# A change to a kernel

A Trainium2 kernel in raw Bass. Each change is traced through the code before it is run; then its result is given, and at the end why.

## The inputs

From the reference program:

~~~python
D_MODEL = 1024
BATCH = 1
SEQ = 512
DEPTH = 1
DEC_BATCH = 8
DEC_SEQ = 4
PAST_LEN = 4096
PAGE_SIZE = 128
N_HEADS_M = 4
HEAD_DIM_M = 256
D_MLSTM = N_HEADS_M * HEAD_DIM_M
MLSTM_CHUNK = 64
POOL_WINDOWS = (2, 4, 8, 16)
N_POOL_GROUPS = 4
POOL_GROUP_DIM = 128
D_POOL = N_POOL_GROUPS * POOL_GROUP_DIM
POOL_BUF = 15
N_EXPERTS = 16
N_EXPERT_GROUPS = 4
EXPERTS_PER_GROUP = N_EXPERTS // N_EXPERT_GROUPS
TOP_K = 2
D_EXPERT = 512
N_IN = 4 * D_MLSTM + 2 * N_HEADS_M + D_POOL + 2 * D_MODEL
ALPHA = (2 * DEPTH) ** 0.25
BETA = (8 * DEPTH) ** -0.25
LN_EPS = 1e-5
kernel_name = "xlstm_pool_moe_hybrid_step"
_drawn_inputs = setup_inputs
def setup_inputs(seed: int = 0) -> dict:
    key = jax.random.key(seed)
    ks = jax.random.split(key, 24)
    nrm = jax.random.normal
    H, dh = N_HEADS_M, HEAD_DIM_M
    forget_bias = jnp.linspace(3.0, 6.0, H)[None, :] + 0.1 * nrm(ks[7], (DEPTH, H))
    input_bias = 0.1 * nrm(ks[8], (DEPTH, H))
    return {
        "x_prompt": nrm(ks[0], (BATCH, SEQ, D_MODEL), jnp.float32),
        "x_sample": nrm(ks[1], (DEC_BATCH, DEC_SEQ, D_MODEL), jnp.float32),
        "state_C": nrm(ks[2], (DEPTH, DEC_BATCH, H, dh, dh), jnp.float32) * dh ** -0.5,
        "state_n": 0.5 * nrm(ks[3], (DEPTH, DEC_BATCH, H, dh), jnp.float32),
        "state_m": 0.5 * nrm(ks[4], (DEPTH, DEC_BATCH, H), jnp.float32),
        "state_pool": nrm(ks[5], (DEPTH, DEC_BATCH, POOL_BUF, D_POOL), jnp.float32),
        "w_in": nrm(ks[6], (DEPTH, D_MODEL, N_IN), jnp.float32) * D_MODEL ** -0.5,
        "b_gate": jnp.concatenate([input_bias, forget_bias], axis=-1).astype(jnp.float32),
        "hn_gain": 1.0 + 0.02 * nrm(ks[9], (DEPTH, H, dh), jnp.float32),
        "w_pool": nrm(ks[10], (DEPTH, N_POOL_GROUPS, POOL_GROUP_DIM, POOL_GROUP_DIM), jnp.float32) * POOL_GROUP_DIM ** -0.5,
        "pool_scale": 1.0 + 0.1 * nrm(ks[11], (DEPTH, D_POOL), jnp.float32),
        "w_proj_a": nrm(ks[12], (DEPTH, D_MLSTM, D_MODEL), jnp.float32) * D_MLSTM ** -0.5,
        "w_proj_b": nrm(ks[13], (DEPTH, D_POOL, D_MODEL), jnp.float32) * D_POOL ** -0.5,
        "w_out": nrm(ks[14], (DEPTH, D_MODEL, D_MODEL), jnp.float32) * (BETA * D_MODEL ** -0.5),
        "ln1_g": 1.0 + 0.02 * nrm(ks[15], (DEPTH, D_MODEL), jnp.float32),
        "ln1_b": 0.02 * nrm(ks[16], (DEPTH, D_MODEL), jnp.float32),
        "ln2_g": 1.0 + 0.02 * nrm(ks[17], (DEPTH, D_MODEL), jnp.float32),
        "ln2_b": 0.02 * nrm(ks[18], (DEPTH, D_MODEL), jnp.float32),
        "w_router": nrm(ks[19], (D_MODEL, N_EXPERTS), jnp.float32) * D_MODEL ** -0.5,
        "b_router": 0.01 * nrm(ks[20], (N_EXPERTS,), jnp.float32),
        "w_e_gate": nrm(ks[21], (DEPTH, N_EXPERTS, D_MODEL, D_EXPERT), jnp.float32) * D_MODEL ** -0.5,
        "w_e_up": nrm(ks[22], (DEPTH, N_EXPERTS, D_MODEL, D_EXPERT), jnp.float32) * D_MODEL ** -0.5,
        "w_e_down": nrm(ks[23], (DEPTH, N_EXPERTS, D_EXPERT, D_MODEL), jnp.float32) * (BETA * D_EXPERT ** -0.5),
    }
def setup_inputs(seed=0):
    import zlib
    import numpy as np
    out = dict(_drawn_inputs(seed))
    spreads = {}
    factors = {}
    for name, (base, spread) in spreads.items():
        noise = np.random.default_rng([zlib.crc32(name.encode()), seed]).standard_normal(out[name].shape)
        drawn = base * np.exp(spread * noise) if base else spread * noise
        out[name] = __import__('jax').numpy.asarray(drawn.astype(out[name].dtype))
    for name, factor in factors.items():
        out[name] = (out[name] * factor).astype(out[name].dtype)
    return out
~~~

## The kernel

This version passes the check below. Parts that the changes do not touch are left out, as marked.

~~~python
from contextlib import ExitStack
import concourse.bass as bass
from concourse import mybir
ALU = mybir.AluOpType
ACT = mybir.ActivationFunctionType
F32 = mybir.dt.float32
F32R = mybir.dt.float32r
BF16 = mybir.dt.bfloat16
I32 = mybir.dt.int32
U32 = mybir.dt.uint32
AX = mybir.AxisListType
P = 128
DM = 1024
SEQ, DB, DT = 512, 8, 4
NS = DB * DT
N = SEQ + NS
PT = SEQ // P
NT = PT + 1
HALF = N // 2
H, DH = 4, 256
# ... lines 21 to 23 left out
VW = DH + 2
# ... lines 25 to 28 left out
XTRA = 8
ROWS = [P] * PT + [NS]
CONST = {}
def _const_columns():
    at = 0
    for name, width in (("ident", P), ("causal", P), ("causal_s", NS), ("seq_of", DB * NS), ("head_sel", H * P),
# ... lines 35 to 40 left out
C_O, C_U, C_O3, C_GA0, C_PB, C_PA0, C_MIX, C_WO, C_MOE = 12, 15, 17, 18, 20, 22, 23, 32, 36
RAW_SLOTS, SPLIT_SLOTS, MOE_SLOTS, EXPERT_SLOTS = 3, 3, 6, 4
CHUNK = 2048
def _wide_order():
    order = [("X", i) for i in range(NT)] + [("G",)]
    def head(h):
        return [("Q", h, 0), ("Q", h, 1), ("K", h, 0), ("K", h, 1), ("V", h), ("W", h)]
# ... lines 48 to 59 left out
    return {unit: i for i, unit in enumerate(order)}
Z = _wide_order()
# ... lines 62 to 66 left out
H_PER_HEAD = 18
S_ROWS = NS // 4
# ... lines 69 to 82 left out
def build(nc, consts, x_prompt, x_sample, state_C, state_n, state_m, state_pool, w_in, b_gate, hn_gain, w_pool,
# ... lines 84 to 92 left out
    y_slots = nc.dram_tensor("y_slots", [(NE + XTRA) * P, DM], F32).ap()
# ... lines 94 to 126 left out
    sil = keep("sil", [H, NS + DB])
    col = keep("col", [P, 3, NT, H])
    sb40 = keep("sb40", [P, H, NS + DB])
# ... lines 130 to 134 left out
    nn = keep("nn", [NS, DH])
# ... lines 136 to 170 left out
    qt, kt, kw = lay(r1, r1 + 13568, ("qt", [P, 2, N], F32), ("kt", [P, 2, SEQ + P], F32), ("kw", [P, PT, DH], F32))
    ve, kwm, pb, ps_ = lay(r1 + 13568, r_moe, ("ve", [P, NT, VW], F32), ("kwm", [P, 2, DH], F32),
                           ("pb", [P, 1280], F32), ("ps_", [NS, NS], F32))
    bm, smk, qm, cp, cb, hh = lay(r_moe, end, ("bm", [P, H, N], F32), ("smk", [P, H, DB, NS], F32),
                                  ("qm", [P, 2, DB, NS], F32), ("cp", [P, 2, VW], F32),
                                  ("cb", [P, DB, 2, VW], F32), ("hh", [P, NT, DH], F32))
# ... lines 177 to 227 left out
    ya, ybk = lay(r_moe, end, ("ya", [P, NT, DM], F32), ("ybk", [P, NT, DM], F32))
    psum = ctx.enter_context(nc.psum_tensor("psum", [P, 8, 512], F32))
    def wide(j):
        return psum[:, 2 * (j % 2):2 * (j % 2) + 2, :]
    def narrow(j):
        return psum[:, 4 + j % 2, :]
    def halves(j):
        return wide(j)[:, :, 0:HALF]
# ... lines 236 to 244 left out
    z_done, t_done, h_done = sem("z_done"), sem("t_done"), sem("h_done")
    z_free = [sem("z_free0"), sem("z_free1")]
# ... lines 247 to 264 left out
    xt_done, xgh_ok, xgl_ok, w_used, sig_ok, hs_ok, hi_done, hth_ok, htl_ok, ya_ok, yd_ok, y_out = (
        sem(n) for n in ("xt_done", "xgh_ok", "xgl_ok", "w_used", "sig_ok", "hs_ok", "hi_done", "hth_ok",
                         "htl_ok", "ya_ok", "yd_ok", "y_out"))
    g_in = [sem("g_in0"), sem("g_in1")]
    ys_out = [sem("ys_out0"), sem("ys_out1")]
    oh2_ok, ix2_done, ix2_ok, held_ok = (sem(n) for n in ("oh2_ok", "ix2_done", "ix2_ok", "held_ok"))
    yg_in = [sem(f"yg_in{i}") for i in range(NT)]
    xal_ok, dve_tail = sem("xal_ok"), sem("dve_tail")
    fin_ok, v2_ok, r2_ok, c2_ok, n2_ok, g2_ok = (sem(n) for n in ("fin_ok", "v2_ok", "r2_ok", "c2_ok", "n2_ok", "g2_ok"))
    def z_room(eng, j):
        if j >= 2:
            eng.wait_ge(z_free[j % 2], j // 2)
    def z_evacuated(eng, j):
        eng.wait_ge(z_free[j % 2], j // 2 + 1)
# ... lines 279 to 295 left out
    def chunk_end(c):
        if c < C_O:
            return Z[(("Q", c // 3, 1), ("K", c // 3, 1), ("W", c // 3))[c % 3]]
        if c < C_U:
            return Z["O", 2 * (c - C_O) + 1]
        if c < C_O3:
            return Z["U", 2 * (c - C_U) + 1]
# ... lines 303 to 312 left out
    def dense_split_hi(eng, c):
        eng.wait_ge(raw_in[c % RAW_SLOTS], 16 * (c // RAW_SLOTS + 1))
        if c >= SPLIT_SLOTS:
            eng.wait_ge(z_done, chunk_end(c - SPLIT_SLOTS) + 1)
        nc.scalar.copy(split_hi[:, c % SPLIT_SLOTS, :], raw[:, c % RAW_SLOTS, :]).then_inc(w_hi, 1)
    def out_split_hi(eng):
        eng.wait_ge(raw_in[(C_WO + 3) % RAW_SLOTS], 16 * ((C_WO + 3) // RAW_SLOTS + 1))
        eng.wait_ge(w_lo, C_WO + 2)
        nc.scalar.copy(last_hi[:], raw[:, (C_WO + 3) % RAW_SLOTS, :]).then_inc(w_hi, 1)
# ... lines 322 to 326 left out
    def dense_split_lo(eng, c):
        eng.wait_ge(w_hi, c + 1)
        slot = c % SPLIT_SLOTS
        nc.vector.tensor_tensor(split_lo[:, slot, :], raw[:, c % RAW_SLOTS, :], split_hi[:, slot, :].bitcast(F32),
                                ALU.subtract).then_inc(w_lo, 1)
# ... lines 332 to 342 left out
    def _(sp):
# ... lines 344 to 351 left out
        def load_state(h):
            for dt in range(2):
                src = state_C[0][:, h, dt * P:(dt + 1) * P, :].rearrange("b p e -> p b e")
                sp.dma_start(cb[:, :, dt, 0:DH], src).then_inc(c_in, 16)
        def store_prompt_state(h):
            sp.wait_ge(cp_ok, h + 1)
            sp.dma_start(C_prompt[0, 0, h].rearrange("(t p) e -> p t e", p=P), cp[:, :, 0:DH]).then_inc(cp_out, 16)
        def store_sample_state(h):
            sp.wait_ge(c_upd, h + 1)
            for dt in range(2):
                sp.dma_start(C_sample[0][:, h, dt * P:(dt + 1) * P, :].rearrange("b p e -> p b e"),
                             cb[:, :, dt, 0:DH]).then_inc(c_out, 16)
        sp.dma_start(cst[:, 0:P], consts[:, 0:P]).then_inc(id_in, 16)
        for i in range(PT):
            sp.dma_start(xn[:, i, :], x_prompt[0, i * P:(i + 1) * P, :]).then_inc(x_in[i], 16)
        sp.dma_start(xn[0:NS, PT, :], x_sample.rearrange("b t d -> (b t) d")).then_inc(x_in[PT], 16)
# ... lines 368 to 373 left out
        for c in range(3, 6):
            load_chunk(c, win((c % 3) * DM + DH))
        def dense_chunk(c):
            if c < C_O:
                src = win((c % 3) * DM + (c // 3) * DH)
            elif c < C_U:
                src = win(3 * DM + 256 * (c - C_O))
            elif c < C_O3:
                src = win(u0 + 256 * (c - C_U))
# ... lines 383 to 426 left out
        sp.wait_ge(z_done, J_WO)
        sp.wait_ge(y_out, 32)
        for i in range(PT):
            sp.dma_start(x1[:, i, :], x_prompt[0, i * P:(i + 1) * P, :]).then_inc(x1in, 16)
        sp.dma_start(x1[0:NS, PT, :], x_sample.rearrange("b t d -> (b t) d")).then_inc(x1in, 16)
# ... lines 432 to 443 left out
        sp.wait_ge(mxl_ok, KT)
        sp.wait_ge(pool_out, 32)
        for n, (wt, half) in enumerate(((w_e_gate, 0), (w_e_gate, 1), (w_e_up, 0), (w_e_up, 1))):
            expert_chunk(n, None, wt, 0, half)
        for n in range(2):
            expert_chunk(4 + n, None, w_e_gate, 1, n)
        def store_rows():
            for i in range(NT):
                sp.wait_ge(x1_ok, i + 1)
                r = ROWS[i]
                sp.dma_start(x1_rows[i * P:i * P + r, :], x1[0:r, i, :]).then_inc(x1_out, 16)
        store_rows()
        sp.wait_ge(x1_out, 16 * NT)
        sp.dma_start(lng[:], ln2_g[0].partition_broadcast(P)).then_inc(ln_in, 16)
        sp.dma_start(lnb[:], ln2_b[0].partition_broadcast(P)).then_inc(ln_in, 16)
        with sp.Fori(1, NE - 1) as e:
            for j, (wt, half) in enumerate(((w_e_up, 0), (w_e_up, 1), (w_e_down, 0), (w_e_down, 1),
                                            (w_e_gate, 0), (w_e_gate, 1))):
                n = 6 + j
                expert_chunk(n % MOE_SLOTS, 6 * e + (C_MOE + n - 6 + 1 - 6), wt,
                             e if j < 2 else e - 1 if j < 4 else e + 1, half)
        for j, (wt, e, half) in enumerate(((w_e_up, NE - 1, 0), (w_e_up, NE - 1, 1), (w_e_down, NE - 2, 0),
                                           (w_e_down, NE - 2, 1), (w_e_down, NE - 1, 0), (w_e_down, NE - 1, 1))):
            n = 90 + j
            expert_chunk(n % MOE_SLOTS, C_MOE + n - 6 + 1, wt, e, half)
        sp.wait_ge(xa_ok, 1)
        extra = sp.value_load(ctl[0:1, XTRA:XTRA + 1], min_val=0, max_val=XTRA)
        with sp.Fori(0, XTRA) as j:
            with sp.If(extra > j):
                e = sp.value_load(ctl[0:1, bass.ds(j, 1)], min_val=0, max_val=NE - 1)
                for m, (wt, half) in enumerate(((w_e_gate, 0), (w_e_gate, 1), (w_e_up, 0), (w_e_up, 1),
# ... lines 475 to 477 left out
        for i in range(NT):
            r = ROWS[i]
            sp.wait_ge(fin_ok, i + 1)
            dst = y_prompt[0, i * P:(i + 1) * P, :] if i < PT else y_sample.rearrange("b t d -> (b t) d")
# ... lines 482 to 489 left out
    def _(pl):
# ... lines 491 to 505 left out
        for b in range(0, XTRA, 4):
            pl.dma_start(y_slots[(NE + b) * P:(NE + b + 4) * P, :].rearrange("(b p) d -> p b d", p=P),
# ... lines 508 to 524 left out
        def gather(e):
            idx = bass.IndirectOffsetOnAxis(ap=idx_i[:, e:e + 1].bitcast(U32), axis=0)
            pl.indirect_dma_start(xg[e % 2][:], None, x1_rows, idx).then_inc(g_in[e % 2], 16)
        def store_y(e):
            pl.wait_ge(ya_ok, e + 1)
            pl.wait_ge(yd_ok, e + 1)
            pl.dma_start(y_slots[e * P:(e + 1) * P, :], ys[e % 2][:]).then_inc(ys_out[e % 2], 16)
# ... lines 532 to 536 left out
        for e in range(2, NE):
            if e in OH_FIRST:
                pl.wait_ge(idx_ok, OH_FIRST.index(e) + 1)
            pl.wait_ge(xt_done, e - 1)
# ... lines 541 to 548 left out
        extra = pl.value_load(ctl[0:1, XTRA:XTRA + 1], min_val=0, max_val=XTRA)
        with pl.Fori(0, XTRA) as j:
            with pl.If(extra > j):
                pl.wait_ge(ix2_ok, j + 1)
                pl.wait_ge(held_ok, j + 1)
                hold()
                idx = bass.IndirectOffsetOnAxis(ap=idx_c[:].bitcast(U32), axis=0)
                pl.indirect_dma_start(xg[0][:], None, x1_rows, idx).then_inc(g_in[0], 16)
                pl.wait_ge(ya_ok, j + (NE + 1))
                pl.wait_ge(yd_ok, j + (NE + 1))
                pl.dma_start(y_slots[bass.ds((j + NE) * P, P), :], ys[0][:]).then_inc(y_out, 16)
                pl.wait_ge(y_out, 16 * j + 48)
            pl.nop()
        for i in range(NT):
            r = ROWS[i]
            for a, buf in enumerate((ya, ybk)):
                idx = bass.IndirectOffsetOnAxis(ap=dest_i[0:r, a, i:i + 1].bitcast(U32), axis=0)
                pl.indirect_dma_start(buf[0:r, i, :], None, y_slots, idx).then_inc(yg_in[i], 16)
        pl.wait_ge(ln_in, 64)
        for i in range(NT + 1):
            if i < NT:
                r = ROWS[i]
                pl.wait_ge(v2_ok, i + 1)
                nc.gpsimd.tensor_tensor(hrs[0:r, i:i + 1], hve[0:r, i:i + 1], minus_half[0:r, 0:1],
                                        ALU.pow).then_inc(r2_ok, 1)
            if i:
                r = ROWS[i - 1]
                pl.wait_ge(n2_ok, i)
                nc.gpsimd.tensor_tensor(x1[0:r, i - 1, :], x1[0:r, i - 1, :], lng[0:r, :], ALU.mult).then_inc(g2_ok, 1)
    @block.scalar
    def _(ac):
        st = Steps(act)
        def two(t):
            return t.rearrange("p (a n) -> p a n", a=2)
        for i in range(NT):
            r = ROWS[i]
            ac.wait_ge(z_done, Z["X", i] + 1)
            src = wide(Z["X", i]).rearrange("p b (q t) -> p (b q) t", q=4)[:, :, 0:r]
            nc.scalar.copy(x_hi[:, 0:KT * N].rearrange("p (k t) -> p k t", k=KT)[:, :, i * P:i * P + r],
# ... lines 588 to 590 left out
        for q in range(2):
            last = nc.scalar.copy(wg_hi[:, :, 32 * q:32 * q + H], wg_raw[:, :, q * H:(q + 1) * H])
# ... lines 593 to 596 left out
        nc.scalar.activation(g_r[:], m_r[:], ACT.Exp).then_inc(act, 1)
        ac.wait_ge(act, 1)
        nc.scalar.activation(m_r[:], g_r[:], ACT.Ln, bias=1.0).then_inc(gate_l, 1)
        dense_split_hi(ac, 2)
        def query(h, c):
            j = Z["Q", h, c]
            ac.wait_ge(z_done, j + 1)
            nc.scalar.copy(two(qt[:, c, :]), halves(j)).then_inc(z_free[j % 2], 1)
        def key(h, c):
            j = Z["K", h, c]
            ac.wait_ge(z_done, j + 1)
            nc.scalar.activation(two(kt[:, c, 0:N]), halves(j), ACT.Copy, scale=DH ** -0.5)
            nc.scalar.activation(kt[:, c, N:].rearrange("p (g n) -> p g n", g=3),
                                 halves(j)[:, 1, SEQ - HALF:].unsqueeze(1).to_broadcast([P, 3, NS]), ACT.Copy,
                                 scale=DH ** -0.5).then_inc(z_free[j % 2], 1)
        query(0, 0)
        query(0, 1)
        dense_split_hi(ac, 3)
        ac.wait_ge(row_ok, 1)
        nc.scalar.activation(em[:], mt[:], ACT.Exp, scale=-1.0).then_inc(em_ok, 1)
        nc.scalar.activation(w_r[:], w_r[:], ACT.Exp).then_inc(em_ok, 1)
        nc.scalar.activation(sil[:], sil[:], ACT.Exp).then_inc(em_ok, 1)
        ac.wait_ge(em_ok, 3)
        for q, row in enumerate((g_r, em, w_r)):
            last = nc.scalar.copy(rep4[:, q, :].rearrange("p (g n) -> p g n", g=4),
                                  row[:, SEQ:N].unsqueeze(1).to_broadcast([H, 4, NS]))
        last.then_inc(em_ok, 1)
        key(0, 0)
        key(0, 1)
        dense_split_hi(ac, 4)
        for h in range(H):
            j = Z["B", h]
            ac.wait_ge(z_done, j + 1)
            nc.scalar.copy(two(bm[:, h, :]), halves(j)).then_inc(z_free[j % 2], 1)
        dense_split_hi(ac, 5)
        def decay(h):
            ac.wait_ge(diag_ok, h + 1)
            for i in range(PT):
                d = pb[:, PB_AT[i]:PB_AT[i] + P]
                nc.scalar.activation(d, d, ACT.Exp)
                if i < PT - 1:
                    w = SEQ - (i + 1) * P
                    nc.scalar.activation(pb[:, PB_AT[i] + P:PB_AT[i] + P + w], bm[:, h, (i + 1) * P:SEQ], ACT.Exp,
                                         bias=ch[h % 2][:, i:i + 1])
            nc.scalar.activation(ps_[:], ps_[:], ACT.Exp).then_inc(e_ok, 1)
        def heads_out(h):
            for c in range(2):
                j = Z["S", h, c]
                ac.wait_ge(z_done, j + 1)
                dst, scale = ht[:, 2 * h + c, :], ch[h % 2][:, 15 + c:16 + c]
                nc.scalar.activation(dst[:, 0:SEQ], wide(j)[:, 0, :], ACT.Copy, scale=scale)
                mine = wide(j)[:, 1, 0:4 * (NS + S_ROWS)].rearrange("p (g n) -> p g n", g=4)[:, :, 0:S_ROWS]
                nc.scalar.activation(dst[:, SEQ:N].rearrange("p (g n) -> p g n", g=4), mine, ACT.Copy, scale=scale
                                     ).then_inc(z_free[j % 2], 1)
        def prompt_state(h):
            if h:
                ac.wait_ge(cp_out, 16 * h)
            for dt in range(2):
                ac.wait_ge(h_done, H_PER_HEAD * h + dt + 1)
                nc.scalar.copy(cp[:, dt, :], psum[:, state_bank(dt), 0:VW]).then_inc(state_free(dt), 1)
        def gate_sig(ct):
            j, s = Z["O", ct], o_gate[ct]
            ac.wait_ge(z_done, j + 1)
            if ct >= 2:
                ac.wait_ge(gl_ok, ct - 1)
            nc.scalar.activation(two(s[:]), halves(j), ACT.Sigmoid).then_inc(z_free[j % 2], 1)
        def gate_high(ct):
            ac.wait_ge(hg_ok, ct + 1)
            nc.scalar.copy(gh[:, ct, :], o_gate[ct][:]).then_inc(gh_ok, 1)
        for h in range(H - 1):
            if h:
                heads_out(h - 1)
            decay(h)
            ac.wait_ge(t_done, T_HEAD + T_PER_HEAD * h + 7)
            ac.wait_ge(qm_ok, h + 1)
            query(h + 1, 0)
            query(h + 1, 1)
            dense_split_hi(ac, 3 * h + 6)
            prompt_state(h)
            key(h + 1, 0)
            key(h + 1, 1)
            dense_split_hi(ac, 3 * h + 7)
            dense_split_hi(ac, 3 * h + 8)
        h = H - 1
        heads_out(h - 1)
        decay(h)
        gate_sig(0)
        ac.wait_ge(t_done, T_HEAD + T_PER_HEAD * h + 7)
        ac.wait_ge(qm_ok, h + 1)
        gate_sig(1)
        gate_high(0)
        gate_high(1)
        dense_split_hi(ac, C_U)
        prompt_state(h)
        gate_sig(2)
        gate_high(2)
        gate_sig(3)
        gate_high(3)
        dense_split_hi(ac, C_U + 1)
# ... lines 696 to 701 left out
        for g in range(NG):
            j = Z["U", g]
            ac.wait_ge(z_done, j + 1)
            nc.scalar.copy(ext[:, g, BUF:BUF + HALF], wide(j)[:, 0, 0:HALF])
            nc.scalar.copy(ext[:, g, BUF + HALF:BUF + SEQ], wide(j)[:, 1, 0:SEQ - HALF])
            v = ext[:, g, BUF + SEQ:EXT].rearrange("p (b t) -> p b t", b=DB)[:, :, BUF:BUF + DT]
            nc.scalar.copy(v, wide(j)[:, 1, SEQ - HALF:HALF].rearrange("p (b t) -> p b t", b=DB)
                           ).then_inc(z_free[j % 2], 1)
# ... lines 710 to 717 left out
        def mix_sig(t, q):
            j = Z["M", t, q]
            ac.wait_ge(z_done, j + 1)
            nc.scalar.activation(two(sg[q][:]), halves(j), ACT.Sigmoid).then_inc(z_free[j % 2], 1)
        def mix_high(t):
            for c in range(2):
                ac.wait_ge(mix_ok, 2 * t + c + 1)
                nc.scalar.copy(mxh[:, (2 * t + c) * N:(2 * t + c + 1) * N], sg[c][:]).then_inc(mxh_ok, 1)
# ... lines 726 to 733 left out
        for g in range(NG):
            j = Z["P", g]
            ac.wait_ge(z_done, j + 1)
            nc.scalar.activation(two(pbh[:, g, :]), halves(j), ACT.Copy, scale=pscale[:, g:g + 1]).then_inc(pbh_ok, 1)
        for ct in range(KT):
            j = Z["PB", ct]
            ac.wait_ge(z_done, j + 1)
            nc.scalar.copy(two(yb[:, ct, :]), halves(j)).then_inc(z_free[j % 2], 1)
# ... lines 742 to 757 left out
        def expert_hi(n, used_sem, used, in_more=0, slot=None):
# ... lines 759 to 761 left out
            nc.scalar.copy(hi, raw2[:, n % MOE_SLOTS, :]).then_inc(w_hi, 1)
        def evac_x1t(i):
            r, j = ROWS[i], Z["XT", i]
            ac.wait_ge(z_done, j + 1)
            src = wide(j).rearrange("p b (q t) -> p (b q) t", q=4)[:, :, 0:r]
            nc.scalar.copy(x1t[i % 2][:, :, 0:r], src).then_inc(z_free[j % 2], 1)
        for i in range(NT - 1):
            evac_x1t(i)
        for n in range(3):
            expert_hi(n, z_done, Z["T", NT - 1] + 1)
# ... lines 772 to 774 left out
        expert_hi(3, z_done, Z["T", NT - 1] + 1)
        nc.scalar.activation(warm[:], const("ones", 1)[:, 0:1], ACT.Sigmoid)
        ac.wait_ge(x1_out, 16 * NT)
        for i in range(NT):
            r = ROWS[i]
            nc.scalar.mul(x1[0:r, i, :], x1[0:r, i, :], ALPHA).then_inc(xal_ok, 1)
        def split_x(e):
            nc.scalar.copy(xgh[e % 2][:], wide(0).rearrange("p b (q t) -> p (b q) t", q=4)).then_inc(xgh_ok, 1)
        def split_h():
            nc.scalar.copy(hth[:], psum[:, 6, :].rearrange("p (q t) -> p q t", q=4)).then_inc(hth_ok, 1)
        def gate_sigmoid():
            nc.scalar.activation(gs[:], psum[:, 2, :], ACT.Sigmoid).then_inc(sig_ok, 1)
        def store_half(e):
            nc.scalar.copy(ys[e % 2][:, 0:512], psum[:, 4, :]).then_inc(ya_ok, 1)
        ac.wait_ge(xt_done, 1)
        split_x(0)
        expert_hi(4, w_used, 1)
        ac.wait_ge(w_used, 2)
        gate_sigmoid()
        expert_hi(5, w_used, 2)
        expert_hi(6, w_used, 3)
        expert_hi(7, w_used, 4)
        ac.wait_ge(xt_done, 2)
        split_x(1)
        ac.wait_ge(hi_done, 1)
        split_h()
        def turn(e, odd, last=False, y_used=None):
            n0 = 10 if odd else 16
            more = 16 * e - (16 if odd else 32)
            for j in range(6):
                if j == 1:
                    ac.wait_ge(w_used, 6 * e)
                    ac.wait_ge(hs_ok, e)
                    gate_sigmoid()
                if j == 4 and not last:
                    ac.wait_ge(xt_done, e + 2)
                    split_x(0 if odd else 1)
                if j < 4 or not last:
                    expert_hi(n0 - 2 + j, w_used, 6 * e + (j - 1), more)
            ac.wait_ge(w_used, 6 * e + 4)
# ... lines 815 to 825 left out
        ac.wait_ge(w_used, 6 * NE)
# ... lines 827 to 829 left out
        with ac.Fori(0, XTRA) as j:
            with ac.If(extra > j):
                ac.wait_ge(xt_done, j + (NE + 1))
                split_x(0)
                for m in range(6):
                    expert_hi(m, w_used, 6 * j + (96 if m < 4 else 93 + m), 16 * j + 256)
                    if m == 3:
                        ac.wait_ge(w_used, 6 * j + 98)
# ... lines 838 to 840 left out
                ac.wait_ge(w_used, 6 * j + 102)
# ... lines 842 to 849 left out
    def _(ve_):
# ... lines 851 to 861 left out
        for i in range(NT):
# ... lines 863 to 865 left out
            src = wide(j).rearrange("p b (q t) -> p (b q) t", q=4)[:, :, 0:r]
            v.tensor_tensor(dst(x_lo), src, dst(x_hi).bitcast(F32), ALU.subtract).then_inc(z_free[j % 2], 1)
# ... lines 868 to 872 left out
        v.memset(ve[:, :, DH:DH + 1], 1.0)
        v.memset(ve[:, :, DH + 1:VW], 0.0)
        v.memset(cb[:, :, :, DH + 1:VW], 0.0)
        dense_split_lo(ve_, 0)
        ve_.wait_ge(gate_in, 32)
        j = Z["G",]
        ve_.wait_ge(z_done, j + 1)
        two = lambda t: t.rearrange("p (a n) -> p a n", a=2)
        v.tensor_copy(two(li[:]), halves(j)[0:H])
        v.tensor_copy(two(lf[:]), halves(j)[32:32 + H]).then_inc(z_free[j % 2], 1)
# ... lines 883 to 886 left out
        dense_split_lo(ve_, 1)
# ... lines 888 to 907 left out
        v.tensor_tensor(sil[:, 0:NS].rearrange("p (b t) -> p b t", b=DB), mp.to_broadcast([H, DB, DT]), samp(m_r),
                        ALU.subtract)
        v.tensor_tensor(sil[:, NS:NS + DB].unsqueeze(2), mp, m_last, ALU.subtract).then_inc(row_ok, 1)
        dense_split_lo(ve_, 2)
        dense_split_lo(ve_, 3)
# ... lines 913 to 916 left out
        v.tensor_copy(sb40[:].rearrange("p h n -> p (h n)"), narrow(T_SIL)[:, 0:H * (NS + DB)]
                      ).then_inc(t_free[T_SIL % 2], 1)
        ve_.wait_ge(t_done, T_N + 1)
        v.tensor_copy(ntr[:].rearrange("p c b h -> p (c b h)"), narrow(T_N)[:, 0:2 * NS]).then_inc(t_free[T_N % 2], 1)
# ... lines 921 to 924 left out
        for g in range(4):
            last = v.tensor_copy(seq4[g * NS:(g + 1) * NS, :], const("tok_seq", NS)[:, 2 * g:2 * g + 2])
        step(last)
        v.tensor_tensor(wm[:], bc(col[:, 2, PT, :], 2, [P, H, 2]), bc(seq4[:], 1, [P, H, 2]), ALU.mult)
        for h in range(H):
            v.tensor_tensor(smk[:, h], bc(sb40[:, h, 0:NS], 1, [P, DB, NS]),
                            const("seq_of").rearrange("p (b t) -> p b t", b=DB), ALU.mult).then_inc(ready, 1)
        ve_.wait_ge(par_in, 48)
        ve_.wait_ge(ready, H)
        dense_split_lo(ve_, 4)
        def values(h):
            j = Z["V", h]
            ve_.wait_ge(z_done, j + 1)
            v.tensor_copy(ve[:, 0:PT, 0:DH], wide(j).rearrange("p b (q n) -> p (b q) n", q=2)
                          ).then_inc(z_free[j % 2], 1)
            j = Z["W", h]
            ve_.wait_ge(z_done, j + 1)
            for g in range(4):
                last = v.tensor_copy(ve[g * NS:(g + 1) * NS, PT, 0:DH], wide(j)[0:NS, 0, 0:DH])
            last.then_inc(z_free[j % 2], 1)
        values(0)
        def gate_mult(ct):
            z_evacuated(ve_, Z["O", ct])
            z_evacuated(ve_, Z["S", ct // 2, ct % 2])
            s = o_gate[ct]
            v.tensor_tensor(s[:], s[:], ht[:, ct, :], ALU.mult).then_inc(hg_ok, 1)
        def gate_low(ct):
            ve_.wait_ge(gh_ok, ct + 1)
            v.tensor_tensor(gl[:, ct, :], o_gate[ct][:], gh[:, ct, :].bitcast(F32), ALU.subtract).then_inc(gl_ok, 1)
        def decay_start(h):
            c = ch[h % 2]
            z_evacuated(ve_, Z["B", h])
            if h >= 2:
                z_evacuated(ve_, Z["S", h - 2, 1])
            v.tensor_copy(c[:, 0:15], col[:, :, :, h].rearrange("p q i -> p (q i)"))
            v.tensor_copy(c[:, 15:17], gain[:, 2 * h:2 * h + 2])
            step(v.tensor_copy(c[:, 17:25], sb40[:, h, NS:NS + DB]))
            for i in range(PT):
                v.scalar_tensor_tensor(pb[:, PB_AT[i]:PB_AT[i] + P], bm[:, h, i * P:i * P + P], c[:, i:i + 1],
                                       const("causal"), ALU.add, ALU.add)
            v.scalar_tensor_tensor(ps_[:], bm[0:NS, h, SEQ:N], c[0:NS, PT:PT + 1], const("causal_s", NS),
                                   ALU.add, ALU.add).then_inc(diag_ok, 1)
        def keys(h, q):
            j = T_HEAD + T_PER_HEAD * h + q
            ve_.wait_ge(t_done, j + 1)
            for k in range(2):
                i = 2 * q + k
                last = v.tensor_scalar(kw[:, i, :], narrow(j)[:, k * DH:(k + 1) * DH], ch[h % 2][:, 10 + i:11 + i],
                                       None, ALU.mult)
            last.then_inc(t_free[j % 2], 1)
        def sample_queries(h):
            if h:
                ve_.wait_ge(c_upd, h)
            v.tensor_copy(cb[:, :, :, DH:DH + 1].rearrange("p b c o -> p b (c o)"),
# ... lines 979 to 981 left out
            for c in range(2):
                last = v.tensor_tensor(qm[:, c], bc(qt[:, c, SEQ:N], 1, [P, DB, NS]), smk[:, h], ALU.mult)
            last.then_inc(qm_ok, 1)
        def sample_keys(h):
            j = T_HEAD + T_PER_HEAD * h + 2
            ve_.wait_ge(t_done, j + 1)
            v.tensor_tensor(kwm[:], bc(narrow(j)[:, 0:DH], 1, [P, 2, DH]), bc(wm[:, h, :], 2, [P, 2, DH]), ALU.mult)
            ve_.wait_ge(e_ok, h + 1)
            v.tensor_tensor(ps_[:], narrow(j)[0:NS, DH:DH + NS], ps_[:], ALU.mult).then_inc(t_free[j % 2], 1)
# ... lines 991 to 996 left out
        def normalised(h, i):
            j, r = T_HEAD + T_PER_HEAD * h + 7 + i, P
            ve_.wait_ge(t_done, j + 1)
            d = narrow(j)[0:r, DH:DH + 1]
# ... lines 1001 to 1003 left out
            v.tensor_scalar(hh[0:r, i, :], narrow(j)[0:r, 0:DH], den[0:r, 1, i:i + 1], None, ALU.mult
# ... lines 1005 to 1007 left out
        def variance(h):
            h_evac(ve_, h, 1)
            v.tensor_copy(ncols[:, 0:8].rearrange("p (c h) -> p c h", c=2)[:, :, h:h + 1], cp[:, :, DH:DH + 1]
# ... lines 1011 to 1016 left out
        def states(h, first, end_):
            for n in range(first, end_):
                b, c = 2 * ((n - 2) % 4) + (n - 2) // 8, (n - 2) // 4 % 2
                ve_.wait_ge(h_done, H_PER_HEAD * h + n + 1)
                v.scalar_tensor_tensor(cb[:, b, c, :], cb[:, b, c, :], ch[h % 2][:, 17 + b:18 + b],
                                       psum[:, state_bank(n), 0:VW], ALU.mult, ALU.add).then_inc(state_free(n), 1)
# ... lines 1023 to 1027 left out
        def states_end(h):
            h_evac(ve_, h, H_PER_HEAD - 1)
            v.tensor_copy(ncols[:, 8:72].rearrange("p (c b h) -> p b c h", c=2, b=DB)[:, :, :, h:h + 1],
                          cb[:, :, :, DH:DH + 1]).then_inc(c_upd, 1)
        for h in range(H):
            last_head = h == H - 1
            decay_start(h)
            if h == 0:
                dense_split_lo(ve_, 5)
# ... lines 1037 to 1041 left out
            if last_head:
# ... lines 1043 to 1046 left out
            if last_head:
                gate_mult(1)
                gate_low(0)
                gate_low(1)
                dense_split_lo(ve_, C_U)
            else:
                dense_split_lo(ve_, 3 * h + 6)
            normalised(h, 0)
            normalised(h, 1)
            if last_head:
                gate_mult(2)
                gate_low(2)
            normalised(h, 2)
            normalised(h, 3)
            if last_head:
                gate_mult(3)
                gate_low(3)
                dense_split_lo(ve_, C_U + 1)
            else:
                dense_split_lo(ve_, 3 * h + 7)
            normalised(h, 4)
            variance(h)
            states(h, 2, 6)
            norm(h)
            states(h, 6, H_PER_HEAD)
            states_end(h)
            if last_head:
                gate_mult(4)
                gate_mult(5)
                gate_low(4)
                gate_low(5)
                dense_split_lo(ve_, C_O3)
            else:
                values(h + 1)
                dense_split_lo(ve_, 3 * h + 8)
        ve_.wait_ge(gl_ok, 6)
        v.memset(ext[:, :, 0:BUF], 0.0)
        dense_split_lo(ve_, C_GA0)
        ve_.wait_ge(t_done, T_POOL + 1)
        hist = narrow(T_POOL)[:, 0:NG * DB * BUF].rearrange("p (g b t) -> p g b t", g=NG, b=DB)
        seqs = lambda t, g: t[:, g, BUF + SEQ:EXT].rearrange("p (b t) -> p b t", b=DB)
        for g in range(NG):
            last = v.tensor_copy(seqs(ext, g)[:, :, 0:BUF], hist[:, g])
        last.then_inc(t_free[T_POOL % 2], 1)
        dense_split_lo(ve_, C_GA0 + 1)
        t_evacuated(ve_, T_POOL)
        z_evacuated(ve_, Z["U", 2])
        z_evacuated(ve_, Z["U", 3])
        v.tensor_copy(po[:, :, 0:BUF], ext[:, :, SEQ:SEQ + BUF])
# ... lines 1096 to 1100 left out
        ve_.wait_ge(z_done, Z["S", H - 1, 1] + 1)
# ... lines 1102 to 1115 left out
        dense_split_lo(ve_, C_PB)
# ... lines 1117 to 1127 left out
        dense_split_lo(ve_, C_PB + 1)
        dense_split_lo(ve_, C_PA0)
        for g in range(NG):
            j = Z["P", g]
            ve_.wait_ge(pbh_ok, g + 1)
            v.scalar_tensor_tensor(two(pbl[:, g, :]), halves(j), pscale[:, g:g + 1], two(pbh[:, g, :]).bitcast(F32),
                                   ALU.mult, ALU.subtract).then_inc(z_free[j % 2], 1)
        dense_split_lo(ve_, C_MIX)
        dense_split_lo(ve_, C_MIX + 1)
        ve_.wait_ge(z_done, Z["PB", KT - 1] + 1)
        v.memset(mxh[:, KT * N:].bitcast(F32), 0.0)
        v.memset(mxl[:, KT * N:].bitcast(F32), 0.0)
        def mix(t):
            for c in range(2):
                j = Z["M", t, 4 + c]
                s = sg[c]
                ve_.wait_ge(z_done, j + 1)
                z_evacuated(ve_, Z["M", t, c])
                v.tensor_tensor(two(s[:]), halves(j), two(s[:]), ALU.mult).then_inc(z_free[j % 2], 1)
# ... lines 1147 to 1154 left out
        dense_split_lo(ve_, C_MIX + 2)
        for t in range(1, 4):
            dense_split_lo(ve_, C_MIX + 3 * t)
            dense_split_lo(ve_, C_MIX + 3 * t + 1)
            mix(t)
            dense_split_lo(ve_, C_MIX + 3 * t + 2)
# ... lines 1161 to 1165 left out
        v.tensor_copy(before_b[:], const("before"))
# ... lines 1167 to 1170 left out
        for a, (r, t) in enumerate(((P, slice(0, PT)), (NS, slice(PT, NT)))):
            j = J_WO + a
            ve_.wait_ge(z_done, j + 1)
            src = wide(j).rearrange("p b (q n) -> p (b q) n", q=2)[0:r, 0:t.stop - t.start, :]
            v.scalar_tensor_tensor(x1[0:r, t, 0:256], x1[0:r, t, 0:256], ALPHA, src, ALU.mult, ALU.add
                                   ).then_inc(z_free[j % 2], 1)
# ... lines 1177 to 1194 left out
        for i in range(NT):
            r, j = ROWS[i], Z["T", i]
            ve_.wait_ge(z_done, j + 1)
            v.scalar_tensor_tensor(x1[0:r, i, 256:DM], x1[0:r, i, 256:DM], ALPHA,
                                   wide(j).rearrange("p b n -> p (b n)")[0:r, 0:DM - 256], ALU.mult, ALU.add
                                   ).then_inc(z_free[j % 2], 1)
# ... lines 1201 to 1212 left out
        v.tensor_tensor(lg[:, 0:PT, :], logits[:, 0:PT, :], bc(brt[:], 1, [P, PT, NE]), ALU.add)
        v.tensor_tensor(lg[0:NS, PT, :], logits[0:NS, PT, :], brt[0:NS, :], ALU.add).then_inc(t_free[T_LOGIT % 2], 1)
# ... lines 1215 to 1274 left out
        def gates_and_slots():
# ... lines 1276 to 1293 left out
            for a, s_ in enumerate((s1, rk)):
# ... lines 1295 to 1302 left out
        def x_low(e):
            v.tensor_tensor(xgl[e % 2][:], wide(0).rearrange("p b (q t) -> p (b q) t", q=4),
                            xgh[e % 2][:].bitcast(F32), ALU.subtract).then_inc(xgl_ok, 1)
        def silu(done):
            ve_.wait_ge(sig_ok, done + 1)
            ve_.wait_ge(dve, st.mark(v.tensor_tensor(gs[:], psum[:, 2, :], gs[:], ALU.mult)))
        def times_up():
            v.tensor_tensor(hs[:], psum[:, 3, :], gs[:], ALU.mult).then_inc(hs_ok, 1)
        def h_low():
            v.tensor_tensor(htl[:], psum[:, 6, :].rearrange("p (q t) -> p q t", q=4), hth[:].bitcast(F32),
                            ALU.subtract).then_inc(htl_ok, 1)
        def store_half(e):
            v.tensor_copy(ys[e % 2][:, 512:DM], psum[:, 5, :]).then_inc(yd_ok, 1)
        ve_.wait_ge(xgh_ok, 1)
        x_low(0)
        moe_split_lo(4, C_MOE + 5)
        silu(0)
        moe_split_lo(5, C_MOE + 6)
        moe_split_lo(6, C_MOE + 7)
        moe_split_lo(7, C_MOE + 8)
        ve_.wait_ge(w_used, 4)
        times_up()
        ve_.wait_ge(xgh_ok, 2)
        x_low(1)
        ve_.wait_ge(hth_ok, 1)
        h_low()
        slots_of(1)
        def turn(e, odd, last=False, y_used=None):
            n0 = 8 if odd else 14
            for j in range(6):
                if j == 4:
                    ve_.wait_ge(w_used, 6 * e + 2)
                    times_up()
                    if not last:
                        ve_.wait_ge(xgh_ok, e + 2)
                        x_low(0 if odd else 1)
                if j < 4 or not last:
                    moe_split_lo(n0 + j, 6 * e + (C_MOE + 3 + j))
                if j == 1:
                    silu(e)
            ve_.wait_ge(w_used, 6 * e + 4)
# ... lines 1344 to 1360 left out
        ve_.wait_ge(w_used, 6 * NE)
# ... lines 1362 to 1364 left out
        with ve_.Fori(0, XTRA) as j:
            st.loop(j, 5)
            with ve_.If(extra > j):
# ... lines 1368 to 1379 left out
                ve_.wait_ge(xgh_ok, j + (NE + 1))
                x_low(0)
                for m in range(6):
                    moe_split_lo(m, 6 * j + (C_MOE + 97 + m))
                    if m == 3:
                        silu(j + NE)
                        ve_.wait_ge(w_used, 6 * j + 100)
                        times_up()
                        ve_.wait_ge(hth_ok, j + (NE + 1))
                        h_low()
                ve_.wait_ge(w_used, 6 * j + 102)
# ... lines 1391 to 1393 left out
        def combine(i):
            r = ROWS[i]
            ve_.wait_ge(yg_in[i], 32)
            ve_.wait_ge(xal_ok, i + 1)
            step2(v.scalar_tensor_tensor(x1[0:r, i, :], ya[0:r, i, :], gates_ab[0:r, 0, i:i + 1], x1[0:r, i, :],
                                         ALU.mult, ALU.add))
            step2(v.scalar_tensor_tensor(x1[0:r, i, :], ybk[0:r, i, :], gates_ab[0:r, 1, i:i + 1], x1[0:r, i, :],
# ... lines 1401 to 1420 left out
    def _(pe):
# ... lines 1422 to 1430 left out
        for i in range(NT):
# ... lines 1432 to 1434 left out
            out = wide(j).rearrange("p b (q t) -> p (b q) t", q=4)
            for k in range(KT):
                last = nc.tensor.transpose(out[:, k, 0:r], xn[0:r, i, whole(k)], ident[0:r, 0:r])
            last.then_inc(z_done, 1)
# ... lines 1439 to 1447 left out
        last.then_inc(z_done, 1)
        def half(j, a, c, col_, rhs_hi, rhs_lo, kk=KT, ks=None):
# ... lines 1450 to 1456 left out
            if a == 1 and (ks is None or ks[-1] == kk - 1):
                last.then_inc(z_done, 1)
# ... lines 1459 to 1461 left out
        def value_part(h, part, parts):
            pairs = [(i, k) for i in range(NT) for k in range(KT)]
            n = len(pairs) // parts
            for i, k in pairs[part * n:part * n + n]:
                j = Z["V", h] if i < PT else Z["W", h]
                if k == 0 and i % PT == 0:
                    z_room(pe, j)
                    pe.wait_ge(w_lo, 3 * h + 3)
                out = wide(j).rearrange("p b (q n) -> p (b q) n", q=2)[:, i % PT, :]
                w_h, w_l = chunk(3 * h + 2, k, 0, DH)
                last = product3(out, xcols(x_hi, k, i * P, P), xcols(x_lo, k, i * P, P), w_h, w_l, k == 0, k == KT - 1)
                if k == KT - 1 and i >= PT - 1:
                    last.then_inc(z_done, 1)
# ... lines 1475 to 1482 left out
        for q, row in enumerate((g_r, em, w_r)):
            for i in range(NT):
                at = (q * NT + i) * H
                src = row[:, i * P:i * P + P] if i < PT else rep4[:, q, :]
# ... lines 1487 to 1489 left out
        for h in range(H):
            at = h * (NS + DB)
            last = mm(narrow(T_SIL)[:, at:at + NS + DB], head_sel[:, whole(h)], sil[:], start=True, stop=True)
# ... lines 1493 to 1495 left out
        for c in range(2):
            last = nc.tensor.transpose(narrow(T_N)[:, c * NS:c * NS + NS], nn[:, whole(c)], ident[0:NS, 0:NS])
        last.then_inc(t_done, 1)
        value_part(0, 0, 1)
        for h in range(H):
# ... lines 1501 to 1505 left out
            last.then_inc(z_done, 1)
        def heads_in(h):
            pe.wait_ge(hn_ok, h + 1)
            for c in range(2):
                j = Z["S", h, c]
                z_room(pe, j)
                for i in range(NT):
                    out = wide(j)[:, i // PT, i % PT * P:i % PT * P + P]
                    last = nc.tensor.transpose(out, hh[:, i, whole(c)], ident)
                last.then_inc(z_done, 1)
        def keys_in(h, q):
            j = T_HEAD + T_PER_HEAD * h + q
            t_room(pe, j)
            if h and q < 2:
                h_evac(pe, h - 1, H_PER_HEAD - 1 - (j % 2 == 0))
            for i in range(2 * q, min(2 * q + 2, NT)):
                for c in range(2):
                    at = (i % 2) * DH + c * P
                    last = nc.tensor.transpose(narrow(j)[:, at:at + P], kt[:, c, i * P:i * P + P], ident)
            if q == 2:
                for c in range(2):
                    last = mm(narrow(j)[0:NS, DH:DH + NS], kt[:, c, SEQ:N], qt[:, c, SEQ:N], start=c == 0,
# ... lines 1528 to 1536 left out
        def prompt_state_in(h):
            z_evacuated(pe, Z["V", h])
            t_evacuated(pe, T_HEAD + T_PER_HEAD * h + 1)
            for c in range(2):
                h_room(pe, h, c)
                for i in range(PT):
                    last = mm(psum[:, state_bank(c), 0:VW], kw[:, i, whole(c)], ve[:, i, :], start=i == 0, stop=i == PT - 1)
                last.then_inc(h_done, 1)
        def rows_out(h, t):
# ... lines 1546 to 1548 left out
            for i in range(t + 1):
                at = PB_AT[i] + (t - i) * P
                last = mm(narrow(j)[:, 0:VW], pb[:, at:at + P], ve[:, i, :], start=i == 0, stop=i == t)
            last.then_inc(t_done, 1)
        def sample_rows_out(h):
# ... lines 1554 to 1558 left out
            z_evacuated(pe, Z["W", h])
            for g in range(4):
                mm(narrow(j)[g * NS:(g + 1) * NS, 0:VW], ps_[:], ve[0:NS, PT, :], start=True, stop=False)
            for q in range(4):
                b, c = q // 2, q % 2
                for g in range(4):
                    last = mm(narrow(j)[g * NS:(g + 1) * NS, 0:VW], qm[:, c, 2 * g + b, :], cb[:, 2 * g + b, c, :],
                              start=False, stop=q == 3)
            last.then_inc(t_done, 1)
        def sample_state_in(h, u):
# ... lines 1569 to 1572 left out
            for g in range(4):
                n = 2 + 4 * u + g
                h_room(pe, h, n)
                rows = slice(g * NS, (g + 1) * NS)
                mm(psum[:, state_bank(n), 0:VW], kwm[rows, b, whole(c)], ve[rows, PT, :], start=True, stop=True
# ... lines 1578 to 1620 left out
        for g in range(NG):
            project(Z["U", g], C_U + g // 2, (g % 2) * P, x_hi, x_lo)
# ... lines 1623 to 1644 left out
        for g in range(NG):
# ... lines 1646 to 1650 left out
            last.then_inc(z_done, 1)
# ... lines 1652 to 1669 left out
        for i in range(NT):
            j = J_WO + i // PT
            if i % PT == 0:
                z_room(pe, j)
            last = out_rows(i, 0, wide(j).rearrange("p b (q n) -> p (b q) n", q=2)[:, i % PT, :])
            if i >= PT - 1:
                last.then_inc(z_done, 1)
        def rest_of_rows(i):
            j = Z["T", i]
            z_room(pe, j)
            for q in range(1, 4):
                pe.wait_ge(w_lo, C_WO + q + 1)
                last = out_rows(i, q, wide(j).rearrange("p b (q n) -> p (b q) n", q=2)[:, q - 1, :])
            last.then_inc(z_done, 1)
        def x1_columns(i):
# ... lines 1685 to 1687 left out
            out = wide(j).rearrange("p b (q t) -> p (b q) t", q=4)
            for k in range(KT):
                last = nc.tensor.transpose(out[:, k, 0:r], x1[0:r, i, whole(k)], ident[0:r, 0:r])
            last.then_inc(z_done, 1)
# ... lines 1692 to 1726 left out
        def rows_in(e):
            out = wide(0).rearrange("p b (q t) -> p (b q) t", q=4)
            cols = xg[e % 2][:].rearrange("t (p k) -> t k p", k=KT)
            for k in range(KT):
                last = nc.tensor.transpose(out[:, k, :], cols[:, k, :], ident)
            last.then_inc(xt_done, 1)
        def up(e, n, bank, half):
# ... lines 1734 to 1739 left out
            last.then_inc(w_used, 1)
        def down(n, half):
# ... lines 1742 to 1745 left out
                    kk = 2 * half + k
                    last = product3(psum[:, 4 + a, :], hth[:, kk, :], htl[:, kk, :], hi[:, at], lo[:, at], kk == 0,
                                    kk == 3)
            last.then_inc(w_used, 1)
        def hidden_in():
            cols = hs[:].rearrange("t (p k) -> t k p", k=4)
            for k in range(4):
                last = nc.tensor.transpose(psum[:, 6, k * P:(k + 1) * P], cols[:, k, :], ident)
            last.then_inc(hi_done, 1)
        pe.wait_ge(g_in[0], 16)
        rows_in(0)
        pe.wait_ge(xgl_ok, 1)
        for n in range(4):
            pe.wait_ge(w_lo, C_MOE + n + 1)
            up(0, n, 2 + n // 2, n % 2)
        pe.wait_ge(g_in[1], 16)
        rows_in(1)
        pe.wait_ge(hs_ok, 1)
        hidden_in()
        def turn(e, odd, n0, next_rows, first=False):
            pe.wait_ge(xgl_ok, e + 1)
            for j in range(4):
                pe.wait_ge(w_lo, 6 * e + (C_MOE + j - 1))
                up(1 if odd else 0, n0 + j, 2 + j // 2, j % 2)
            if next_rows is not None:
                pe.wait_ge(*next_rows)
                rows_in(0 if odd else 1)
            pe.wait_ge(htl_ok, e)
            if not first:
                pe.wait_ge(yd_ok, e - 1)
                pe.wait_ge(ya_ok, e - 1)
            for j in range(4, 6):
# ... lines 1778 to 1781 left out
        turn(1, True, 4, (g_in[0], 32), first=True)
        rows_of(1)
        turn(2, False, 10, (g_in[1], 32))
        rows_of(2)
        turn(3, True, 16, (g_in[0], 48))
        with pe.Fori(2, NE // 2 - 1) as t:
            turn(2 * t, False, 10, (g_in[1], 16 * t + 16))
            turn(2 * t + 1, True, 16, (g_in[0], 16 * t + 32))
        turn(NE - 2, False, 10, (g_in[1], 16 * (NE // 2)))
# ... lines 1791 to 1798 left out
        with pe.Fori(0, XTRA) as j:
            with pe.If(extra > j):
# ... lines 1801 to 1806 left out
                pe.wait_ge(g_in[0], 16 * j + 16 * (NE // 2 + 1))
                rows_in(0)
# ... lines 1809 to 1824 left out
_OUTS = [(1, SEQ, DM), (DB, DT, DM), (1, 1, H, DH, DH), (1, 1, H, DH), (1, 1, H), (1, 1, BUF, NG * GD),
         (1, DB, H, DH, DH), (1, DB, H, DH), (1, DB, H), (1, DB, BUF, NG * GD)]
def _constants():
# ... lines 1828 to 1833 left out
    s = np.arange(NS)[None, :]
# ... lines 1835 to 1837 left out
    put("seq_of", (np.arange(DB)[:, None] == np.arange(NS)[None, :] // DT).reshape(1, -1))
# ... lines 1839 to 1851 left out
def kernel(**inputs):
# ... lines 1853 to 1861 left out
    for i, shape in enumerate(_OUTS):
# ... lines 1863 to 1866 left out
~~~

## The check

Each version is built for the chip and then run in the instruction-level simulator with its race detector on. The run must end, and the outputs must be finite and agree with the reference within bounds. A version can fail by a data race, a semaphore race, a deadlock, NaN or inf, wrong values, a read of memory that it has not written, or a refusal by the build. The simulator fills memory that was never written with NaN and refuses most reads of bytes that still belong to an earlier tile.

## Change 1, to the kernel above

~~~diff
--- before.py
+++ after.py
@@ -561,9 +561,10 @@
             pl.nop()
         for i in range(NT):
             r = ROWS[i]
-            for a, buf in enumerate((ya, ybk)):
+            for a, buf in enumerate((ya, ya)):
+                if a: pl.wait_ge(yg_in[i], 16)
                 idx = bass.IndirectOffsetOnAxis(ap=dest_i[0:r, a, i:i + 1].bitcast(U32), axis=0)
-                pl.indirect_dma_start(buf[0:r, i, :], None, y_slots, idx).then_inc(yg_in[i], 16)
+                pl.indirect_dma_start(buf[0:r, i, :], None, y_slots, idx, compute_op=ALU.add if a else ALU.bypass).then_inc(yg_in[i], 16)
         pl.wait_ge(ln_in, 64)
         for i in range(NT + 1):
             if i < NT:
~~~

### Trace

1. The diff has one hunk, in the Pool block. The loop `for a, buf in enumerate((ya, ybk))` becomes `(ya, ya)`. When `a` is 1, `pl.wait_ge(yg_in[i], 16)` is added before the gather. The gather gains `compute_op=ALU.add if a else ALU.bypass`. Touched: SBUF buffers `ya` and `ybk`, DRAM `y_slots`, indices `dest_i`, semaphores `yg_in[0..4]`. No shape, allocation or PSUM bank changes.

2. Semaphore counts. For i=0, the `a=0` gather adds 16 to `yg_in[0]`, Pool waits for 16, and the `a=1` gather adds 16, giving 32. i=2 and i=4 do the same on their own semaphores. The consumer is `ve_.wait_ge(yg_in[i], 32)` in `combine`. At the new wait only one DMA is in flight on that semaphore, so 16 can only mean that the first gather finished. Could the wait hang? It needs only the gather issued just before it, which depends on nothing later. Every value is reached.

3. Do the two gathers race on `ya[0:r, i, :]`? The second reads and later writes the destination that the first wrote. The Trainium skill's DMA page says that placing two DMAs on one queue does not order them, that an accumulating DMA needs the earlier one's semaphore, and that the full increment of 16 means all data landed. `if a: pl.wait_ge(yg_in[i], 16)` supplies exactly that. Different i write disjoint middle indices of `ya`. The second gather of i=0 and the first of i=1 may overlap in time, but on different bytes. DVE reads `ya` only after 32. This pair is closed.

4. Is the accumulating form legal? It is issued by `pl`, so it runs on SWDGE, which the skill's table names as the path for accumulate. `ya` and `y_slots` are both F32, so there is no cast. Each destination row is named once: r rows of `buf[0:r, i, :]`. Repeated source rows would be harmless in a gather. The destination is SBUF, not PSUM. Nothing printed gives a refusal.

5. Who reads the result? `combine(i)` is unchanged. Its first step is x1 += `ya[0:r, i, :]` * `gates_ab[0:r, 0, i:i + 1]`, and its second reads `ybk[0:r, i, :]` with `gates_ab[0:r, 1, i:i + 1]`. With yA and yB the two selected expert rows, the first term becomes g0*(yA + yB) instead of g0*yA. The second term should be g1*yB, but the gather that supplied it now lands in `ya`. The intended sum g0*yA + g1*yB is therefore not formed. Even a zero `ybk` would give g0*(yA + yB), correct only where g1 equals g0.

6. What does `ybk` hold? `lay(r_moe, end, ("ya", ...), ("ybk", ...))` gives each 5*1024*4 = 20480 bytes per partition, so `ybk` covers offsets 20480 to 40960 from `r_moe`, if packed in order. The earlier layout there is bm 8704, smk 4096, qm 2048, cp 2064, cb 16512 and hh 5120, ending at about 38,550. The row for i=0, 20480 to 24576, falls inside `cb` (about 16,900 to 33,400), whose columns were written by the `load_state` DMAs, the memset and `sample_queries`. So this is written memory with stale content, either `cb` or whatever a later layout put there. Middle trip i=2, 28672 to 32768, is likewise inside `cb`.

7. Could i=4 read unwritten bytes? Its range is 36864 to 40960, with about 2,400 bytes past `hh`, on 32 partitions. The layouts of lines 177 to 227 are left out, so whether something wrote them is open. That leaves NaN or an unwritten read possible, not shown.

8. Is the stale read of `ybk` a race with its old writers? The former gathers wrote `ybk` and had to follow the old users through Pool's earlier waits, some of which are left out. Those waits still precede the remaining gathers into `ya`. DVE's wait for `yg_in[i]` at 32 follows Pool's issue of them, so the ordering carries over. The remaining `combine` steps use `step2`, unchanged.

9. Size of the error. `combine` feeds `v2_ok`, `r2_ok` and the final normalisation, hence `y_prompt` and `y_sample`. The stale term is scaled by g1, a router gate, on every row, and adds unrelated data of the order of the state values or weights. Normalisation cannot remove it.

10. Weighing. The new read-modify-write is properly fenced by the wait on 16. The certain fault is arithmetic: two expert rows share gate 0, and gate 1 multiplies bytes no gather wrote. This is met on every schedule. An unwritten read or NaN in the tail of `ybk` is a smaller possibility, resting on unprinted layouts. The forecast is finite but wrong outputs.

Verdict before the run: it gives wrong values (chance of passing: 2 in 100).

### Result

The version read memory that it had not written, or went out of bounds.

~~~text
RuntimeError: Attempt to read data for sbuf tensor ybk_182 (id: 139) accessed memory that's potentially conflicting with
  - xgl1_167 (line 99, 
~~~

## Trying a fix

Steps 5 and 10 found it: `combine` reads `ybk`, which no gather writes, so `ybk_182` meets bytes still owned by `xgl1_167`; the message is cut there. A repair needs (g0-g1)*yA before accumulation and g1*(yA+yB) after, with the accumulation waiting for the first read.

~~~diff
--- before.py
+++ after.py
@@ -271,4 +271,5 @@
     yg_in = [sem(f"yg_in{i}") for i in range(NT)]
     xal_ok, dve_tail = sem("xal_ok"), sem("dve_tail")
+    ya_read = sem("ya_read")
     fin_ok, v2_ok, r2_ok, c2_ok, n2_ok, g2_ok = (sem(n) for n in ("fin_ok", "v2_ok", "r2_ok", "c2_ok", "n2_ok", "g2_ok"))
     def z_room(eng, j):
@@ -563,5 +564,7 @@
             r = ROWS[i]
             for a, buf in enumerate((ya, ya)):
-                if a: pl.wait_ge(yg_in[i], 16)
+                if a:
+                    pl.wait_ge(yg_in[i], 16)
+                    pl.wait_ge(ya_read, i + 1)
                 idx = bass.IndirectOffsetOnAxis(ap=dest_i[0:r, a, i:i + 1].bitcast(U32), axis=0)
                 pl.indirect_dma_start(buf[0:r, i, :], None, y_slots, idx, compute_op=ALU.add if a else ALU.bypass).then_inc(yg_in[i], 16)
@@ -1395,9 +1398,15 @@
         def combine(i):
             r = ROWS[i]
+            for n in range(NT if i == 0 else 0):
+                rn = ROWS[n]
+                ve_.wait_ge(yg_in[n], 16)
+                ve_.wait_ge(xal_ok, n + 1)
+                step2(v.tensor_tensor(gates_ab[0:rn, 0, n:n + 1], gates_ab[0:rn, 0, n:n + 1],
+                                      gates_ab[0:rn, 1, n:n + 1], ALU.subtract))
+                v.scalar_tensor_tensor(x1[0:rn, n, :], ya[0:rn, n, :], gates_ab[0:rn, 0, n:n + 1], x1[0:rn, n, :],
+                                       ALU.mult, ALU.add).then_inc(ya_read, 1)
             ve_.wait_ge(yg_in[i], 32)
-            ve_.wait_ge(xal_ok, i + 1)
-            step2(v.scalar_tensor_tensor(x1[0:r, i, :], ya[0:r, i, :], gates_ab[0:r, 0, i:i + 1], x1[0:r, i, :],
-                                         ALU.mult, ALU.add))
-            step2(v.scalar_tensor_tensor(x1[0:r, i, :], ybk[0:r, i, :], gates_ab[0:r, 1, i:i + 1], x1[0:r, i, :],
+            ve_.wait_ge(ya_read, i + 1)
+            step2(v.scalar_tensor_tensor(x1[0:r, i, :], ya[0:r, i, :], gates_ab[0:r, 1, i:i + 1], x1[0:r, i, :],
                                          ALU.mult, ALU.add))
         tail = Steps(dve_tail)
~~~

The two terms sum to g0*yA + g1*yB, and `ybk` is never read. `ya_read` keeps each accumulation behind the first read of its rows. All five first reads come before any `combine` tail, so Pool can finish its gathers before the `r2_ok` work that Vector may await. Risks are the unprinted `step2`, the unprinted order of `combine` calls, another reader of `gates_ab`, and one more semaphore. None looks likely to bite. Chance of passing: 83 in 100.

The patched version passed the check.

The run confirms that with `ya_read` the two reads of `ya` around the accumulation pass the check; it was not run on a chip. The patch cures the fault and keeps the accumulation into `ya`. Its pair of weights is one way to form the sum, not the only one. It gives up overlap: each accumulation waits for a Vector read, and Pool issues the next row tile's gathers only then. Placing all first reads in `combine(0)` rests on a guess at the left-out calls, and no run tested that hunk alone.

## Why change 1 failed

The deciding rule comes from the check's statement: the simulator refuses most reads of bytes that still belong to an earlier tile. Before the change, the gather with `a` equal to 1 wrote `ybk[0:r, i, :]` ahead of that read, and `ve_.wait_ge(yg_in[i], 32)` covered both buffers. After it, 32 proves only that two gathers landed in `ya`.

A chip would be harmed too. By the code it would form g0*(yA + yB) plus g1 times leftover bytes, wrong on the rows whenever those differ from the intended sum (not run).

The trace in hindsight. Steps 5 and 6 reached the cause. The error is in what followed. Step 6 said "So this is written memory with stale content", and steps 7 and 10 looked for a refusal only in never-written bytes, taking for granted that a read of stale written bytes runs on to a value comparison. The check's statement already made step 6's own finding a refused read, met before any output is compared. Step 10's forecast of finite but wrong outputs, and the verdict of wrong values, fall with that assumption.

The message names an `xgl1` tensor, which step 6's "whatever a later layout put there" allows for. Step 9 took the stale data to be of the order of the state values or weights. By `x_low`, an `xgl` tile holds what remains of the gathered rows after their high part `xgh` is subtracted, so that size is not supported for the tile named. The overlap arithmetic of step 6 sufficed to show that `ybk` lies over earlier tensors.

Step 5's second fault, gate 0 applied to both expert rows, is real by the code. No run shows it, as the refusal stopped this one. The patched version does not have it: it weights yA by g0 - g1 before the accumulation and the sum by g1 after it.

To carry over. When a change redirects the writes of one buffer into another, look for every remaining read of the abandoned name. If that buffer overlays earlier tensors, this check refuses most such reads before any wrong value is compared.
